# A change to a kernel

A Trainium2 kernel in Tile. Each change is traced through the code before it is run; then its result is given, and at the end why.

## The inputs

From the reference program:

~~~python
D_MODEL = 2048
BATCH = 1
SEQ = 256
DEPTH = 1
ATT_HEADS = 16
ATT_KV_HEADS = 2
HEAD_DIM = 64
ATT_WIDTH = ATT_HEADS * HEAD_DIM
KV_WIDTH = ATT_KV_HEADS * HEAD_DIM
GROUP = ATT_HEADS // ATT_KV_HEADS
WINDOW = 128
BLOCK = 128
ROT_DIM = HEAD_DIM // 4
ROPE_THETA = 500000.0
HG_HEADS = 8
HG_EXPAND = 128
HG_HEAD_V = 128
HG_F_WIDTH = HG_HEADS * HG_EXPAND
HG_V_WIDTH = HG_HEADS * HG_HEAD_V
CHUNK = 64
N_LB = DEPTH + 1
FFN_HIDDEN = ((8 * D_MODEL // 3 + 255) // 256) * 256
N_MOD = 6
IN_COLS = ATT_WIDTH + 2 * KV_WIDTH + 2 * HG_F_WIDTH + 2 * HG_V_WIDTH + 2 * D_MODEL
EPS = 1e-6
PLE_DIM = 256
ATT_HEAD_DIM = 64
ATT_WIDTH_2 = D_MODEL // 2
ATT_HEADS_2 = ATT_WIDTH_2 // ATT_HEAD_DIM
BAND_CHUNKS = 9
MAX_REL_DIST = 256
GLA_HEADS = 4
GLA_WIDTH = D_MODEL // 2
GLA_DV = GLA_WIDTH // GLA_HEADS
GLA_KEY_WIDTH = GLA_WIDTH // 2
GLA_DK = GLA_KEY_WIDTH // GLA_HEADS
GLA_GATE_RANK = 16
GLA_GATE_TAU = 16.0
MIX_WIDTH = ATT_WIDTH_2 + GLA_WIDTH
D_FF = 5632
CONV_WIDTH = 3
def setup_inputs(seed=0):
    out = dict(first_inputs(seed))
    for name, value in second_inputs(seed + 1).items():
        if name != "x":
            out[name + "_2"] = value
    return out
def setup_inputs(seed=0):
    import zlib
    import numpy as np
    out = dict(_drawn_inputs(seed))
    spreads = {}
    factors = {'attn_sinks': 2.68,
     'hg_lower_bounds': 3.502,
     'gla_norm_w_2': 3.563,
     'b_ffn_conv_2': 4.668,
     'norm_ple_w_2': 27.221,
     'att_rel_bias_2': 3.854}
    for name, (base, spread) in spreads.items():
        noise = np.random.default_rng([zlib.crc32(name.encode()), seed]).standard_normal(out[name].shape)
        drawn = base * np.exp(spread * noise) if base else spread * noise
        out[name] = __import__('jax').numpy.asarray(drawn.astype(out[name].dtype))
    for name, factor in factors.items():
        out[name] = (out[name] * factor).astype(out[name].dtype)
    return out
~~~

## The kernel

This version passes the check below. Parts that the changes do not touch are left out, as marked.

~~~python
from contextlib import ExitStack
import numpy as np
import concourse.bass as bass
import concourse.tile as tile
from concourse import mybir
F32 = mybir.dt.float32
F32R = mybir.dt.float32r
I32 = mybir.dt.int32
U8 = mybir.dt.uint8
AF = mybir.ActivationFunctionType
ALU = mybir.AluOpType
AX = mybir.AxisListType
PSUM = bass.MemoryType.PSUM
D = 2048
T = 256
KD = D // 128
# ... lines 17 to 22 stand in the diff
def _r(a, n):
    return list(range(a, a + n))
def _split(name, w, kts, blocks):
    out, c = [], 0
    for j, n in enumerate(blocks):
        out.append((f"{name}{j}", w, _r(128 * c, 128 * n), kts, "A" if n == 4 else "C"))
        c += n
    return out
def _ffn(name, w_up, w_down):
    out = []
    for pi, (t0, nt) in enumerate(PARTS):
        for i in range(nt // 2):
            c = 128 * (t0 + 2 * i)
            out.append((f"{name}u{t0 // 2 + i}", w_up, _r(c, 256) + _r(FF + c, 256), _r(0, KD), "A"))
        out += _split(f"{name}d{pi}_", w_down, _r(t0, nt), COLS_DOWN if pi == len(PARTS) - 1 else (4, 4, 4, 4))
    return out
def _groups():
    g = []
# ... lines 41 to 63 stand in the diff
    g += _ffn("f", "w_ffn_in", "w_ffn_out")
    def w2(name, c, n, form="A"):
        g.append((name, "w_in_2", _r(c, n), al, form))
    w2("qk", 3072, 1024, "C")
    w2("lr", 6144, 128)
    w2("vg0", 4096, 512, "B")
    w2("vg1", 4608, 512, "B")
    for j in range(2):
        w2(f"ka{j}", 1024 + 512 * j, 512, "C")
        w2(f"qa{j}", 512 * j, 512, "C")
        w2(f"va{j}", 2048 + 512 * j, 512, "B")
    w2("rg0", 5120, 512, "C")
    w2("rg1", 5632, 512, "C")
    g += _split("p", "w_out_2", _r(0, 4) + _r(8, 8) + _r(4, 4), COLS)
    g += _ffn("s", "w_ffn_up_2", "w_ffn_down_2")
    g += _split("pg", "w_ple_gate_2", al, COLS)
    return g
# ... lines 81 to 90 stand in the diff
            hus.append((gi, kts[a:a + nk], (0, len(cols)), a == 0, a + nk >= len(kts)))
    return hus
def _pack_weights(inputs):
    groups, hus = _groups(), _half_units()
    out = np.empty((len(hus) // 2, 128, 2048), np.float32)
    mats = {}
    for i, (gi, kts, rng, _, _) in enumerate(hus):
        name, w, cols, _, _ = groups[gi]
        cols = cols[rng[0]:rng[1]]
# ... lines 100 to 106 left out
        blk = out[i // 2, :, 1024 * (i % 2):1024 * (i % 2) + 1024].reshape(128, len(kts), n)
        runs, s = [], 0
        for e in range(1, n + 1):
            if e == n or cols[e] != cols[e - 1] + 1:
                runs.append((s, e))
                s = e
        for j, kt in enumerate(kts):
# ... lines 114 to 123 left out
_o = 0
for _n, _c in _VECS:
    _VOFF[_n] = _o
    _o += _c
NV = _o
EARLY = 4
LATE = 20
CHUNKS = ((0, 4), (4, 4), (8, 4), (12, 2), (14, 2))
OUTS = ((0, 2), (2, 2), (4, 4), (8, 4), (12, 4))
LEVELS = (1, 2, 4, 8, 16, 32)
def _consts():
    p = np.arange(128)
    f = np.arange(256)
# ... lines 137 to 170 left out
def _pack(inputs):
    a = {k: np.asarray(v) for k, v in inputs.items()}
    vec = np.empty((128, NV), np.float32)
    for n, c in _VECS:
        v = a[n].reshape(-1, 128)
        vec[:, _VOFF[n]:_VOFF[n] + c] = v.T
    ada = np.ascontiguousarray(a["w_ada"][0].T).reshape(96, 128, 2048)
    xT = np.ascontiguousarray(a["x"][0].T.reshape(KD, 128, T).transpose(1, 0, 2))
    pT = np.ascontiguousarray(a["p_2"][0, 0].T.reshape(2, 128, T).transpose(1, 0, 2))
    cf, cu = _consts()
    return {
        "x": xT, "p": pT, "c": a["c"].reshape(1, D), "pos": a["positions"].reshape(1, T),
# ... lines 183 to 186 left out
_SHAPES = {
    "x": (128, KD, T), "p": (128, 2, T), "c": (1, D), "pos": (1, T), "ada": (96, 128, 2048),
# ... lines 189 to 191 left out
class Tiles:
    def __init__(self, model, name, width, dt=F32):
        self.model, self.name, self.width, self.dt = model, name, width, dt
        self.per = 1024 // width
        self.slots = {}
    def __getitem__(self, kt):
        i = kt // self.per
        if i not in self.slots:
            self.slots[i] = self.model.slot(self.name, self.dt).rearrange("p (k c) -> p k c", c=self.width)
        return self.slots[i][:, kt % self.per, :]
class Model:
    def __init__(self, ctx, tc, ins, out, dbg=None):
# ... lines 204 to 211 left out
        self.mp = pool("mp", 1)
        self.pst = pool("pst", 8, space=PSUM)
        self.n = 0
        self.bgq = []
# ... lines 216 to 222 stand in the diff
    def t(self, tag="t", shape=(128, 256), dt=F32, **k):
        return self.tp.tile(list(shape), dt, tag=tag, name=self.nm(tag), **k)
    def m(self, tag, shape, dt=F32, bufs=1):
        return self.mp.tile(list(shape), dt, tag=tag, name=self.nm(tag), bufs=bufs)
    def slot(self, name, dt=F32):
# ... lines 228 to 233 stand in the diff
        return self.pst.tile([128, 512], F32, tag="st", name=self.nm("mi"))
    def act(self, out, in_, func=AF.Copy, **k):
        self.nc.scalar.activation(out=out, in_=in_, func=func, **k)
    def tt(self, out, a, b, op):
        self.nc.vector.tensor_tensor(out=out, in0=a, in1=b, op=op)
    def add(self, out, a, b):
        self.tt(out, a, b, ALU.add)
    def mul(self, out, a, b):
        self.tt(out, a, b, ALU.mult)
    def sub(self, out, a, b):
# ... lines 244 to 259 left out
    def split(self, dst, kt, src):
        d = dst[kt]
        self.act(d[:, 0:256], src)
        self.sub(d[:, 256:512], src, d[:, 0:256].bitcast(F32))
    def splits(self, dst, kts, srcs):
        for kt, s in zip(kts, srcs):
            self.act(dst[kt][:, 0:256], s)
        for kt, s in zip(kts, srcs):
            self.sub(dst[kt][:, 256:512], s, dst[kt][:, 0:256].bitcast(F32))
    def lin(self, ps, out=None):
        if out is None:
            out = self.t()
        if self.form == "C":
# ... lines 273 to 276 left out
        self.add(out, ps[:, 0:256], lo)
        return out
    def rstd_from(self, ps, dim, out):
        sq = self.t()
        self.act(sq, ps, AF.Sqrt, scale=1.0 / dim, bias=self.eps)
        self.nc.vector.reciprocal(out, sq)
    def first_norm(self, c1):
        self.crow = [self.slot("crow") for _ in range(2)]
        sq = []
        for i in range(4):
            sq.append(self.slot("sq"))
            self.act(sq[i], self.xt.slots[i].rearrange("p k c -> p (k c)"), AF.Square)
            r = self.misc()
# ... lines 290 to 292 left out
            if i:
                self.add(sq[0], sq[0], sq[i])
        s = sq[0]
        self.add(s[:, 0:512], s[:, 0:512], s[:, 512:1024])
        self.add(s[:, 0:256], s[:, 0:256], s[:, 256:512])
        self.rstd_from(self.col_sum(s[:, 0:256]), D, self.rstd)
    def load_x(self, i):
# ... lines 300 to 302 left out
        self.nc.sync.dma_start(self.xt.slots[i], self.ins["x"][:, 4 * i:4 * i + 4, :])
    def setup(self):
# ... lines 305 to 314 left out
        pos = self.slot("pos", I32)[:, 0:T]
        nc.sync.dma_start(pos, ins["pos"].to_broadcast([128, T]))
# ... lines 317 to 328 left out
        self.cu = self.cst.tile([128, NCU], U8, name="cu")
        self.ST = [self.cst.tile([128, 256], F32, name=f"ST{i}") for i in range(2)]
        self.scr = self.dram.tile([4, 128, 1024], F32, name="scr")
# ... lines 332 to 338 stand in the diff
        self.cui = [self.slot("cu", I32)[:, 0:NCU // 2] for _ in range(2)]
        for i in range(2):
            nc.sync.dma_start(self.cui[i], ins["cu"][:, NCU // 2 * i:NCU // 2 * (i + 1)])
# ... lines 342 to 345 left out
    def plan(self):
        self.groups, self.hus = _groups(), _half_units()
        self.gidx = {g[0]: i for i, g in enumerate(self.groups)}
        gstart = {}
        for i, h in enumerate(self.hus):
            if h[2]:
                gstart[self.groups[h[0]][0]] = i
        at = {}
        def spread(units, a, b):
# ... lines 355 to 378 stand in the diff
                self.loads.append((kind, i))
            elif kind == "h" and i % 2 == 0:
                self.loads.append((kind, i // 2))
        self.lp = self.early = self.flying = self.sp = 0
        self.raw, self.conv = {}, {}
        self.cv_done = 0
        self.hd = {}
    def load_ahead(self):
        while self.lp < len(self.loads):
            kind, i = self.loads[self.lp]
            early = kind == "a" and (i < 32 or i in self.late)
            if early:
# ... lines 391 to 393 left out
                r = [self.slot("ada") for _ in range(2)]
                for n in range(2):
                    self.nc.sync.dma_start(r[n], self.ins["ada"][i, :, 1024 * n:1024 * n + 1024])
            else:
# ... lines 398 to 400 left out
                t = self.rawp.tile([128, 2048], F32, tag="raw", name=self.nm("raw"))
                self.nc.sync.dma_start(t, self.ins["ada" if kind == "a" else "w"][i])
                r = [t[:, 0:1024], t[:, 1024:2048]]
            self.raw[(kind, i)] = r
            self.lp += 1
    def do_ada(self, u):
# ... lines 407 to 409 left out
        ttr(r[0], r[0], self.crow[0], 1.0, self.vcol("b_ada", u), ALU.mult, ALU.add, acc)
        ttr(r[1], r[1], self.crow[1], 1.0, acc, ALU.mult, ALU.add, self.mod[:, u:u + 1])
# ... lines 412 to 421 left out
    def do_conv(self, i):
        r = self.raw[("h", i // 2)][i % 2]
        hi, lo = self.conv[i]
        self.sub(lo, r, hi.bitcast(F32))
# ... lines 426 to 428 left out
    def convert_to(self, i):
        while self.cv_done <= min(i, len(self.hus) - 1) and self.sp < len(self.seq):
            kind, k = self.seq[self.sp]
            self.load_ahead()
            if kind == "a":
                self.do_ada(k)
            elif kind == "p":
                self.conv_high(k)
            elif kind == "t":
                self.start_tile(k)
            elif kind == "u":
# ... lines 440 to 445 left out
    def do_mm(self, i):
        gi, kts, rng, first, last = self.hus[i]
        name, _, cols, allk, form = self.groups[gi]
        nc_ = rng[1] - rng[0]
# ... lines 450 to 473 stand in the diff
            for b in range(nb):
                ps = bank[n]
                n += 1
                for j, kt in enumerate(kts):
                    st = first and j == 0
                    en = last and j == len(kts) - 1
                    xt = rt[kt]
                    if f == "B":
                        xh, xl = xt[:, 128 * b:128 * b + 128], xt[:, 256 + 128 * b:384 + 128 * b]
                        self.mm(ps, xh, hi[:, j, c0:c0 + 512], st, False)
# ... lines 484 to 487 left out
                    if f == "A":
                        self.mm(ps, wh, xt, st, False)
                        self.mm(ps[:, 0:256], wl, xt[:, 0:256], False, en)
                    else:
                        self.mm(ps, wh, xt[:, 0:256], st and b % 2 == 0, False)
                        self.mm(ps, wh, xt[:, 256:512], False, False)
                        self.mm(ps, wl, xt[:, 0:256], False, en)
    def bank(self, misc=False):
        if misc:
            return self.misc()
        return self.pst.tile([128, 512], F32, tag="st", name=self.nm("st"))
    def later(self, d, fn, *a):
        self.pending.append([d, lambda: fn(*a)])
    def bg_step(self):
# ... lines 502 to 504 left out
        todo = [p for p in q if p[0] <= 0]
        self.pending = [p for p in q if p[0] > 0]
        for p in todo:
            p[1]()
        while self.bgq:
            kind = self.bgq[0][0]
            stag = {"att": 2, "att2": 4, "hgrn": 11, "gla": 8, "misc": 99}[kind]
            if any(a[0] == kind and a[2] < stag for a in self.active):
                break
            self.active.append(self.bgq.pop(0) + [0])
        for a in list(self.active):
            try:
                next(a[1])
                a[2] += 1
            except StopIteration:
                self.active.remove(a)
    def ensure(self, cond):
        while not cond():
            assert self.bgq or self.active or self.pending
            self.bg_step()
    def bg_drain(self):
        self.ensure(lambda: not (self.bgq or self.active or self.pending))
    def run(self):
        self.plan()
        self.setup()
# ... lines 530 to 536 stand in the diff
                self.before(name)
            if name == "p0" and kts[0] == 4:
# ... lines 539 to 545 stand in the diff
    def before(self, name):
        pre = name.rstrip("0123456789_")
        if pre in ("q", "kv", "qh", "ga", "g", "gh", "fu", "su", "qk", "lr", "vg", "ka", "qa", "va", "rg", "pg"):
            self.rhs = self.h
        if pre == "ya":
            if name == "ya0":
                self.ensure(lambda: self.att_done == 8)
            self.rhs = self.attn
        elif pre == "yh":
            if name == "yh0":
                self.ensure(lambda: self.hg_done == 8)
            self.rhs = self.ohl
        elif name == "o0":
            self.rhs = self.mhl
            for i in range(4):
                self.later(4 + 4 * i, self.load_x, i)
            self.later(6, self.load_p)
        elif name == "o3":
            self.split_p()
        elif name == "pp0":
            self.rhs = self.phl
        elif name == "fu0":
            self.pre_ffn()
            self.rhs = self.h
        elif pre in ("fd", "sd"):
            self.rhs = self.hid
        elif name == "qk":
            self.post_ffn()
            self.rhs = self.h
        elif name == "rg0":
            pass
        elif name == "p0":
            self.ensure(lambda: self.att2_done >= 4)
            self.rhs = self.yhl
# ... lines 580 to 585 stand in the diff
        self.form = self.groups[self.gidx[name]][4]
        self.nb = len(self.groups[self.gidx[name]][2]) // 128
        getattr(self, "af_" + pre)(name[len(pre):], ps)
    def square_to(self, acc, src, first):
        if first:
            self.act(acc, src, AF.Square)
        else:
            sq = self.t()
            self.act(sq, src, AF.Square)
            self.add(acc, acc, sq)
    def col_sum(self, acc):
        r = self.misc()
        self.mm(r[:, 0:256], self.ones, acc)
        return r[:, 0:256]
    def start_tile(self, kt):
# ... lines 601 to 606 left out
        self.mul(n, self.x(kt), self.rstd)
        self.stt(G, self.mod[:, 16 + kt:17 + kt], 1.0, self.vcol("g_pre_mix", kt), ALU.add, ALU.mult)
# ... lines 609 to 613 left out
    def start_low(self):
        d, h = self.start_h
        self.sub(d[:, 256:512], h, d[:, 0:256].bitcast(F32))
    def norm_tile(self, kt, G, shift):
        n = self.t()
        self.mul(n, self.x(kt), self.rstd)
# ... lines 620 to 623 left out
        self.sub(d[:, 256:512], h, d[:, 0:256].bitcast(F32))
    def lower_bounds(self):
# ... lines 626 to 630 left out
        self.sub(w[:, 1, :], l0, w[:, 0, :])
        self.sub(w[:, 2, :], l1, w[:, 0, :])
        self.act(w[:, 1:3, :], w[:, 1:3, :], AF.Exp)
        self.add(w[:, 0, :], w[:, 1, :], w[:, 2, :])
        self.nc.vector.reciprocal(w[:, 0, :], w[:, 0, :])
        self.mul(self.lb, w[:, 1, :], w[:, 0, :])
        self.ts(self.omlb, self.lb, -1.0, ALU.mult, 1.0, ALU.add)
    def rope_tables(self, pos):
        V = [self.slot("v") for _ in range(2)]
        W = [self.slot("w") for _ in range(2)]
        s = self.slot("s")
        alo, pf, rr, w = (s[:, 256 * i:256 * i + 256] for i in range(4))
        ahi = self.m("X", (128, 256), F32R, bufs=4)
        ang = alo
        self.nc.vector.tensor_copy(pf, pos)
        self.ts(ang, pf, self.invf, ALU.mult)
        self.nc.vector.tensor_copy(ahi, ang)
        self.sub(alo, ang, ahi.bitcast(F32))
        inv2pi = 0.15915494309189535
        cs, rem = [], inv2pi
        for _ in range(4):
# ... lines 652 to 654 left out
            cs.append(float(c))
# ... lines 656 to 659 left out
        def frac(dst, v, k):
            self.ts(k, v, magic, ALU.add)
            self.ts(k, k, magic, ALU.subtract)
            self.sub(dst, v, k)
# ... lines 664 to 666 left out
        frac(V[0], V[0], W[0])
        yield
        frac(V[1][:, 0:768], V[1][:, 0:768], W[1][:, 0:768])
        yield
        self.add(V[0][:, 256:1024], V[0][:, 256:1024], V[1][:, 0:768])
        self.add(V[0][:, 0:512], V[0][:, 0:512], V[0][:, 512:1024])
        self.add(rr, V[0][:, 0:256], V[0][:, 256:512])
        yield
# ... lines 675 to 681 stand in the diff
            frac(rr, rr, k)
            self.ts(w, rr, 6.283185307179586, ALU.mult)
            self.ts(w, w, lim, ALU.min, -lim, ALU.max)
            self.act(dst, w, AF.Sin)
            yield
        self.ts(self.cos, self.cos, self.rm, ALU.mult, self.rm1, ALU.add)
    def rope(self, src, dst):
        r = self.misc()
        self.mm(r[:, 0:256], self.rot, src)
        a = self.t()
        self.mul(a, r[:, 0:256], self.sin)
# ... lines 693 to 707 stand in the diff
        k, v = self.t("sum", bufs=4), self.t("sum", bufs=4)
        self.act(k, ps[0])
        self.act(v, ps[1])
        def f():
            self.rope(k, self.kr[0])
            r = self.misc()
# ... lines 714 to 716 left out
        def g():
            r = self.misc()
            self.mm(r[:, 0:256], self.swap, self.kr[0])
            self.act(self.kr[1], r[:, 0:256])
            self.attn = self.hls("att")
            self.att_done = 0
            self.bgq[0:0] = [["att", self.attention1(i)] for i in range(8)]
# ... lines 724 to 730 stand in the diff
            self.tt(v(mx), v(mx), sk, ALU.max)
            self.tt(v(w[:, 1, :]), sk, v(mx), ALU.subtract)
        self.ts(w[:, 0, :], mx, -1.0, ALU.mult)
        return w
    def softmax_exp(self, lm, w, nh, sink=None):
        if sink is not None:
            self.act(w[:, 1, :], w[:, 1, :], AF.Exp)
        for h in range(nh):
            for t in range(2):
                sl = lm[:, h, 0:256] if t == 0 else lm[:, h, 256:384]
                c = 2 * h + t
                self.act(sl, sl, AF.Exp, bias=w[:, 0, c:c + 1], accum_out=w[:, 2, c:c + 1])
    def softmax_den(self, w, sink=None):
        if sink is not None:
            self.add(w[:, 2, :], w[:, 2, :], w[:, 1, :])
        self.nc.vector.reciprocal(w[:, 3, :], w[:, 2, :])
    def p_transpose(self, P):
        PT = self.m("PT", (128, 2, 384))
        for e in range(2):
            r = self.misc()
# ... lines 751 to 754 left out
    def pv(self, PT, vfun, d):
        o = self.misc()
        cols = (slice(128, 256), slice(128, 256), slice(0, 128))
        for n in range(3):
            for e in range(2):
                self.mm(o[64 * e:64 * e + 64, cols[n]], vfun(e, n % 2), PT[:, e, 128 * n:128 * n + 128], n == 0, n > 0)
# ... lines 761 to 768 stand in the diff
            r = self.misc()
            g = (2 * i + e) // 8
            kk = self.kr[0 if e == g else 1][64 * e:64 * e + 64, :]
            q = self.qT[i][64 * e:64 * e + 64, :]
            self.mm(r[:, 0:256], q[:, 128:256], kk)
            self.mm(r[:, 256:384], q[:, 0:128], kk[:, 0:128], False)
            ttr(lm[:, e, 0:256], r[:, 0:256], self.band, 0.125, -3.0e38, ALU.add, ALU.max, mx[:, 2 * e:2 * e + 1])
            ttr(lm[:, e, 256:384], r[:, 256:384], self.band[:, 128:256], 0.125, -3.0e38, ALU.add, ALU.max,
                mx[:, 2 * e + 1:2 * e + 2])
        w = self.softmax_max(mx, 2, sink)
        yield
        self.softmax_exp(lm, w, 2, sink)
        yield
        self.softmax_den(w, sink)
        for e in range(2):
# ... lines 784 to 789 stand in the diff
        def vfun(e, tt):
            g = (2 * i + e) // 8
            return self.vn[:, tt, 64 * g:64 * g + 64]
        self.pv(PT, vfun, self.attn[i])
        self.att_done += 1
        if self.dbg and i == 7:
            for n in range(4):
                self.dbg(f"attn{n}", self.attn.slots[n])
    def af_st(self, rest, ps):
        self.fT = self.f32s("fT")
        self.iv = [self.slot("iv").rearrange("p (a c) -> p a c", a=2) for _ in range(2)]
# ... lines 801 to 807 stand in the diff
        for j in range(2):
            for tt in range(2):
                self.act(self.iv[j][:, tt, :], self.gps2[2 * j + tt])
# ... lines 811 to 820 stand in the diff
        ST = self.ST[h % 2]
        X = self.m("X", (128, 512), bufs=4)
        F = self.m("F1", (128, 256))
        self.act(F, sig, AF.Identity, scale=self.omlb[:, h:h + 1], bias=self.lb[:, h:h + 1])
        self.mul(X[:, 0:256], q, F)
# ... lines 826 to 829 left out
        def up(X, F, m):
# ... lines 831 to 837 left out
            self.mul(G, ap(F, 0, [[2, n]]), ap(F, 1, [[2, n]]))
# ... lines 839 to 844 left out
        def put(r, off, m):
            li = LEVELS.index(m)
            self.nc.vector.copy_predicated(
                ST.rearrange("p (b two m) -> p b two m", two=2, m=m)[:, :, 1, :],
                self.cu[:, 128 * li:128 * li + 128].rearrange("p (b m) -> p b m", m=m),
                r[:, off:off + 128].rearrange("p (b m) -> p b m", m=m))
        def put_diag(r):
            self.nc.vector.copy_predicated(ST, self.cu[:, 768:1024], r[:, 256:512])
# ... lines 853 to 858 left out
        r = self.misc()
# ... lines 860 to 871 left out
        r = self.misc()
# ... lines 873 to 880 left out
        r = self.misc()
# ... lines 882 to 886 left out
        r = self.misc()
# ... lines 888 to 893 left out
        S = self.m("S", (128, 3, 128))
        vs = self.iv[h // 4][:, :, 128 * (h % 4):128 * (h % 4) + 128]
        ra = self.misc()
        rb = self.misc()
# ... lines 898 to 900 left out
        self.nc.vector.tensor_copy(S[:, 0, :], ra[:, 0:128])
        self.stt(S[:, 1, :], S[:, 0, :], F64[:, 1:2], rb[:, 0:128], ALU.mult, ALU.add)
        self.stt(S[:, 2, :], S[:, 1, :], F64[:, 2:3], ra[:, 128:256], ALU.mult, ALU.add)
        yield
        yield
        o = self.misc()
        for p in range(2):
            self.mm(o[:, 128 * p:128 * p + 128], vs[:, p, :], ST[:, 128 * p:128 * p + 128], p == 0, False)
        for c in range(1, 4):
            self.mm(o[:, 64 * c:64 * c + 64], S[:, c - 1, :], X64[:, 64 * c:64 * c + 64], False, c == 3)
        osb = self.fT[h]
        self.act(osb, o[:, 0:256])
        sq = self.t()
        self.act(sq, o[:, 0:256], AF.Square)
        yield
        r = self.misc()
        self.mm(r[:, 0:256], self.ones, sq)
# ... lines 918 to 922 left out
        self.mul(osb, osb, rs)
        if self.dbg and h == 7:
            for n in range(2):
                self.dbg(f"oh{n}", self.fT.slots[n])
        while h not in self.gates:
            yield
# ... lines 929 to 937 stand in the diff
            self.gh = self.f32s("gh")
        for b in range(4):
# ... lines 940 to 949 stand in the diff
            self.ohl = self.hls("ohl")
            self.gate = self.f32s("gate")
        for b in range(4):
            self.act(self.gate[4 * j + b], ps[b], AF.Sigmoid)
            self.gates.append(4 * j + b)
    def hg_out(self, h):
        g = self.gate[h]
        self.stt(g, self.fT[h], self.vcol("hg_norm", 0), g, ALU.mult, ALU.mult)
        self.split(self.ohl, h, g)
    def af_yh(self, rest, ps):
        j = int(rest)
# ... lines 961 to 963 left out
        for b in range(4):
            w = self.t("sum", bufs=4)
            ws.append(w)
            self.mul(w, ps[b], self.gh[4 * j + b])
            self.later(1, self.add, w, w, self.mg[4 * j + b])
        for b in (0, 2):
            self.later(2 + b // 2, self.splits, self.mhl, [4 * j + b, 4 * j + b + 1], ws[b:b + 2])
    def y_sum(self, kt, y):
        if kt == 0:
            self.acc = self.m("k1", (128, 256), bufs=5)
            self.ysq = []
# ... lines 975 to 981 stand in the diff
    def gains(self, gate0, gname):
        self.gg = self.m("gg", (128, 16))
        self.mul(self.gg, self.mod[:, gate0:gate0 + 16], self.vcols(gname, 0, 16))
    def y_rstd(self):
        r = self.misc()[:, 0:256]
        self.mm(r, self.ones, self.acc, True, False)
        for n, sq in enumerate(self.ysq):
            self.mm(r, self.ones, sq, False, n == len(self.ysq) - 1)
        self.rstd_from(r, D, self.rstd)
    def af_o(self, rest, ps):
# ... lines 992 to 994 left out
        for b in range(self.nb):
            self.lin(ps[b], self.ys[self.kt0 + b])
        for b in range(self.nb):
# ... lines 998 to 1000 left out
            else:
                self.later(2 + b // 2, self.y_sum, kt, self.ys[kt])
        if self.kt0 == 8:
            self.later(4, self.warm, AF.Sqrt)
    def residual(self, kts):
        a, n = kts[0], len(kts)
        y = self.ys.slots[a // 4][:, a % 4:a % 4 + n, :]
        x = self.xt.slots[a // 4][:, a % 4:a % 4 + n, :]
# ... lines 1009 to 1015 stand in the diff
        self.splits(self.phl, [0, 1], [self.pT[:, kt, :] for kt in range(2)])
    def warm(self, func):
        w = self.m("warm", (128, 1))
        self.act(w, self.one, func)
    def af_pp(self, rest, ps):
        j = int(rest)
# ... lines 1022 to 1027 left out
        if j == 0:
            for a, n in CHUNKS:
                self.residual(_r(a, n))
            self.G = self.m("G", (128, 16))
            self.stt(self.G, self.mod[:, 64:80], 1.0, self.vcols("g_pre_ffn", 0, 16), ALU.add, ALU.mult)
            self.xsq = {}
        else:
            self.x1_squares(j - 1)
            if self.dbg and j == 3:
                for i in range(4):
                    self.dbg(f"x1_{i}", self.xt.slots[i])
    def pp_out(self, j, ps):
        st = self.slot("pps").rearrange("p (k t) -> p k t", k=4)
        for b in range(4):
            self.act(st[:, b, :], ps[b])
        self.nc.sync.dma_start(self.scr[j].rearrange("p (k t) -> p k t", k=4), st)
    def x1_squares(self, i):
        a, n = CHUNKS[i]
        sq = self.slot("sq").rearrange("p (k c) -> p k c", c=256)
        self.act(sq[:, 0:n, :], self.xt.slots[a // 4][:, a % 4:a % 4 + n, :], AF.Square)
        for k in range(n):
            self.xsq[a + k] = sq[:, k, :]
    def pre_ffn(self):
        r = self.misc()
# ... lines 1052 to 1054 left out
        for kt in range(KD):
            self.mm(r[:, 0:256], self.ones, self.xsq[kt], kt == 0, kt == KD - 1)
# ... lines 1057 to 1060 left out
        pair = lambda p: range(2 * p, 2 * p + 2) if p < KD // 2 else ()
        def norm(p):
            for kt in pair(p):
                self.mul(n[kt], self.x(kt), self.rstd)
        def modulate(p):
            for kt in pair(p):
# ... lines 1067 to 1069 left out
        def low(p):
            for kt in pair(p):
                self.sub(self.h[kt][:, 256:512], hh.pop(kt), self.h[kt][:, 0:256].bitcast(F32))
# ... lines 1073 to 1079 left out
        for p in range(KD // 2):
            if p < 3:
                stage(p)
            else:
                self.later(p - 2, stage, p)
    def hid_put(self, tile_i, src):
        self.split(self.hid, tile_i, src)
    def af_fu(self, rest, ps):
        i = int(rest)
# ... lines 1089 to 1091 left out
        ss = [self.lin(ps[b], self.t("sum", bufs=4)) for b in range(4)]
        def f():
            for b in range(2):
                self.act(ss[b], ss[b], AF.Silu)
            for b in range(2):
                self.mul(ss[b], ss[b], ss[2 + b])
# ... lines 1098 to 1144 left out
        for kt in range(KD):
# ... lines 1146 to 1197 left out
    def gla(self, h):
        q, k = self.qg[h], self.kg[h]
        ST = self.ST[h % 2]
# ... lines 1201 to 1203 left out
        W = self.m("X", (128, 512), bufs=4)
# ... lines 1205 to 1229 left out
        X = E[:, 256:512]
        self.mul(X, k, X)
        yield
        yield
        r = self.misc()
        for p in range(2):
            self.mm(r[:, 128 * p:128 * p + 128], X[:, 128 * p:128 * p + 128], Y[:, 128 * p:128 * p + 128], p == 0)
        r2 = self.misc()
# ... lines 1238 to 1242 left out
        self.nc.vector.copy_predicated(ST, self.cu[:, 1024:1280], r[:, 0:256])
        yield
        S = self.slot("Sg")[:, 0:768].rearrange("p (a b) -> p a b", a=3)
        vs = self.vg[h // 2][:, :, 256 * (h % 2):256 * (h % 2) + 256]
        ra = self.misc()
        rb = self.misc()
# ... lines 1249 to 1252 left out
        self.nc.vector.tensor_copy(S[:, 0, :], ra[:, 0:256])
        self.stt(S[:, 1, :], S[:, 0, :], dec[:, 1:2], rb[:, 0:256], ALU.mult, ALU.add)
        self.stt(S[:, 2, :], S[:, 1, :], dec[:, 2:3], ra[:, 256:512], ALU.mult, ALU.add)
        yield
        yield
        o = self.misc()
        for e in range(2):
            for p in range(2):
                self.mm(o[:, 256 * e + 128 * p:256 * e + 128 * p + 128], vs[:, p, 128 * e:128 * e + 128],
                        ST[:, 128 * p:128 * p + 128], e == 0 and p == 0, False)
            for c in range(1, 4):
                self.mm(o[:, 256 * e + 64 * c:256 * e + 64 * c + 64], S[:, c - 1, 128 * e:128 * e + 128],
# ... lines 1265 to 1267 left out
        sq = self.m("X", (128, 512), bufs=4)
        self.act(sq, o, AF.Square)
        yield
        yield
        r = self.misc()
        self.mm(r[:, 0:256], self.ones, sq[:, 0:256], True, False)
        self.mm(r[:, 0:256], self.ones, sq[:, 256:512], False, True)
# ... lines 1275 to 1279 left out
        for e in range(2):
            self.mul(self.og[2 * h + e], self.og[2 * h + e], rs)
        if self.dbg and h == 3:
            for n in range(2):
                self.dbg(f"og{n}", self.og.slots[n])
        self.gla_done += 1
    def af_ka(self, rest, ps):
# ... lines 1287 to 1289 left out
    def af_qa(self, rest, ps):
# ... lines 1291 to 1293 left out
    def af_va(self, rest, ps):
        j = int(rest)
# ... lines 1296 to 1304 left out
        self.bgq += [["att2", self.attention2(j, i, self.qa[i], self.ka[i], va)] for i in range(4)]
    def bias_load(self, pair):
        src = self.ins["bias"]
        cs = []
        for h in (2 * pair, 2 * pair + 1):
            c = self.m("k1", (128, 256), bufs=5)
            self.nc.sync.dma_start(c, bass.AP(tensor=src.tensor, offset=src.offset + 513 * h + 129,
                                              ap=[[1, 128], [1, 256]]))
            self.nc.gpsimd.memset(c[0:64, 0:64], NEG)
# ... lines 1314 to 1321 stand in the diff
            r = self.misc()
            kk = kt[64 * e:64 * e + 64, :]
            q = qt[64 * e:64 * e + 64, :]
            self.mm(r[:, 0:256], q[:, 128:256], kk)
            self.mm(r[:, 256:384], q[:, 0:128], kk[:, 128:256], False)
            ttr(lm[:, e, 0:256], r[:, 0:256], bias[e], 1.0, -3.0e38, ALU.add, ALU.max, mx[:, 2 * e:2 * e + 1])
            ttr(lm[:, e, 256:384], r[:, 256:384], bias[e][:, 0:128], 1.0, -3.0e38, ALU.add, ALU.max,
                mx[:, 2 * e + 1:2 * e + 2])
        w = self.softmax_max(mx, 2)
# ... lines 1331 to 1333 left out
        self.softmax_exp(lm, w, 2)
# ... lines 1335 to 1337 left out
        for e in range(2):
            self.act(P[:, e, 255::-1], lm[:, e, 0:256], AF.Copy, scale=w[:, 3, 2 * e:2 * e + 1])
            self.act(P[:, e, 383:255:-1], lm[:, e, 256:384], AF.Copy, scale=w[:, 3, 2 * e + 1:2 * e + 2])
# ... lines 1341 to 1350 left out
        if self.dbg and self.att2_done == 8:
            for n in range(4):
                self.dbg(f"ya2_{n}", self.yhl.slots[n])
    def af_rg(self, rest, ps):
        j = int(rest)
# ... lines 1356 to 1358 left out
        for b in range(4):
            kt = 4 * j + b
            s = self.t("sum", bufs=4)
            self.rmul(s, ps[b])
            self.later(2, self.act, s, s, AF.Silu)
            self.later(3 + b // 2, self.stt, s, self.og[kt], self.vcol("gla_norm_w_2", kt % 2), s, ALU.mult, ALU.mult)
            ss.append(s)
        for b in (0, 2):
            self.later(4 + b // 2, self.splits, self.yhl, [8 + 4 * j + b, 9 + 4 * j + b], ss[b:b + 2])
    def x_tile(self, kt, s, gname):
        self.add(self.x(kt), self.x(kt), s)
        self.later(1, self.h_tile, gname, kt)
        self.later(2 + kt % 4, self.x_square, kt)
    def af_p(self, rest, ps):
        if self.kt0 == 0:
            self.new_h()
        for b in range(self.nb):
            kt = self.kt0 + b
            s = self.lin(ps[b], self.t("sum", bufs=4))
            self.later(1, self.x_tile, kt, s, "norm_ffn_w_2")
        if kt == KD - 1:
            self.later(7, self.x_rstd)
            if self.dbg:
                self.later(7, lambda: [self.dbg(f"x3_{i}", self.xt.slots[i]) for i in range(4)])
    def af_su(self, rest, ps):
        i = int(rest)
        if 2 * i in [p[0] for p in PARTS]:
            self.hid = self.hls("hid")
        ss = [self.lin(ps[c], self.t("sum", bufs=4)) for c in range(4)]
        bi = [2 * i, 2 * i + 1, 44 + 2 * i, 45 + 2 * i]
        us, aa = [], []
        def tap(c, o):
            self.stt(aa[c], us[c][:, o:o + 256], self.vcol("w_ffn_conv_2", 88 * o + bi[c]), aa[c], ALU.mult, ALU.add)
        def w1():
            for c in range(4):
                u = self.m("X", (128, 512), bufs=4)[:, 0:258]
                us.append(u)
                self.nc.gpsimd.memset(u[:, 0:2], 0.0)
# ... lines 1397 to 1403 stand in the diff
        def w3():
            for c in range(2):
                tap(c, 1)
# ... lines 1407 to 1413 left out
        def w5():
            for b in range(2):
                self.mul(aa[b], aa[b], aa[2 + b])
# ... lines 1417 to 1419 left out
        for d, f in zip((1, 2, 3, 4, 5, 5), (w1, w2, w3, w4, w5, w6)):
            self.later(d, f)
    def af_sd(self, rest, ps):
        end = int(rest.split("_")[0]) == len(PARTS) - 1
        if end and self.kt0 == 0:
            self.new_h()
            self.pps = self.f32s("pp")
            for a in range(4):
                self.pps[4 * a]
                self.nc.sync.dma_start(self.pps.slots[a], self.scr[a].rearrange("p (k t) -> p k t", k=4))
        for b in range(self.nb):
            kt = self.kt0 + b
            s = self.lin(ps[b], self.t("sum", bufs=4))
            if end:
                self.later(1, self.x_tile, kt, s, "norm_ple_w_2")
            else:
                self.later(1, self.add, self.x(kt), self.x(kt), s)
        if end and kt == KD - 1:
            self.later(7, self.x_rstd)
            if self.dbg:
                self.later(7, lambda: [self.dbg(f"x4_{i}", self.xt.slots[i]) for i in range(4)])
    def af_pg(self, rest, ps):
        kts = _r(self.kt0, self.nb)
        ss = [self.t("sum", bufs=4) for _ in kts]
        for s, p in zip(ss, ps):
            if self.form == "C":
# ... lines 1446 to 1448 left out
        def w1(form=self.form):
            for s in ss:
                if form != "C":
                    self.rmul(s, s)
            for s in ss:
                self.act(s, s, AF.Sigmoid)
            if kts[-1] == KD - 1:
                self.warm(AF.Sqrt)
        def w2():
            for kt, s in zip(kts, ss):
                self.mul(s, s, self.pps[kt])
            for kt, s in zip(kts, ss):
                self.add(self.x(kt), self.x(kt), s)
        def w3():
            if kts[0] == 0:
                self.acc = self.m("k1", (128, 256), bufs=5)
                self.ysq = []
            for kt in kts:
                x = self.x(kt)
# ... lines 1468 to 1474 stand in the diff
            self.later(d, f)
    def finish(self):
        self.bg_drain()
        self.y_rstd()
        for a, n in OUTS:
            x = self.xt.slots[a // 4][:, a % 4:a % 4 + n, :]
# ... lines 1481 to 1486 left out
def kernel(**inputs):
# ... lines 1488 to 1491 left out
    for name, a in _pack(inputs).items():
        arrays[f"in_{name}_dram"] = a
        args[name] = nc.dram_tensor(f"in_{name}_dram", a.shape, mybir.dt.from_np(a.dtype), kind="ExternalInput").ap()
    out = nc.dram_tensor("out_0_dram", (128, KD, T), F32, kind="ExternalOutput").ap()
# ... lines 1496 to 1499 left out
    return np.ascontiguousarray(got.transpose(2, 1, 0).reshape(1, T, D))
~~~

## The check

Each version is built for the chip and then run in the instruction-level simulator with its race detector on. The run must end, and the outputs must be finite and agree with the reference within bounds. A version can fail by a data race, a semaphore race, a deadlock, NaN or inf, wrong values, a read of memory that it has not written, or a refusal by the build. The simulator fills memory that was never written with NaN and refuses most reads of bytes that still belong to an earlier tile. Tile gives a tile its slot at its first write; tiles of one tag take their slots in the order in which the code first writes them, while other ready work may be reordered; a deadlock over slots is found when the kernel is built.

## Change 1, to the kernel above

~~~diff
--- before.py
+++ after.py
@@ -17,6 +17,8 @@
 FF = 5632
 EPS = 1e-6
 PARTS = ((0, 10), (10, 10), (20, 12), (32, 12))
+KSA = 8
+ORDER = "qh0 kv q0 q1 qh1 g0 ga0 ga1 ya0 ga2 ya1 ga3 ya2 ya3 g1 gh0 gh1 gh2 yh0 gh3 yh1 yh2 yh3"
 COLS = (4, 4, 4, 2, 1, 1)
 COLS_DOWN = (4, 4, 4, 2, 2)
 NEG = -1.0e30
@@ -41,23 +43,20 @@
     al = _r(0, KD)
     def w1(name, c, n, form="A"):
         g.append((name, "w_in", _r(c, n), al, form))
+    g.append(("sa", "w_in", _r(1280, 1024) + _r(0, 1024), _r(0, KSA), "T"))
     w1("st", 2304, 1024, "S")
     g[-1][2].extend(_r(3328, 1024))
-    w1("qh0", 1280, 512, "C")
-    w1("q0", 0, 512, "C")
-    w1("q1", 512, 512, "C")
-    w1("kv", 1024, 256, "C")
-    w1("qh1", 1792, 512, "C")
-    w1("g0", 4352, 512, "C")
-    for j in range(4):
-        w1(f"ga{j}", 5376 + 512 * j, 512, "C")
-        g.append((f"ya{j}", "w_attn_proj", _r(512 * j, 512), _r(0, 8), "C"))
-    w1("g1", 4864, 512, "C")
-    for j in range(5):
-        if j < 4:
-            w1(f"gh{j}", 7424 + 512 * j, 512, "C")
-        if j > 0:
-            g.append((f"yh{j - 1}", "w_hgrn_proj", _r(512 * (j - 1), 512), _r(0, 8), "C"))
+    for name in ORDER.split():
+        j = int(name.lstrip("gayhqkv") or 0)
+        if name[:2] in ("ya", "yh"):
+            w = {"ya": "w_attn_proj", "yh": "w_hgrn_proj"}[name[:2]]
+            g.append((name, w, _r(512 * j, 512), _r(0, 8), "C"))
+        elif name[0] == "q":
+            g.append((name, "w_in", _r((1280 if name[1] == "h" else 0) + 512 * j, 512), _r(KSA, KD - KSA), "C"))
+        elif name == "kv":
+            w1(name, 1024, 256, "C")
+        else:
+            w1(name, {"g": 4352, "ga": 5376, "gh": 7424}[name.rstrip("0123")] + 512 * j, 512, "C")
     g += _split("o", "w_out", al, COLS)
     for j in range(4):
         g.append((f"pp{j}", "w_ple_proj_2", _r(512 * j, 512), _r(0, 2), "C"))
@@ -81,10 +80,10 @@
 def _half_units():
     hus = []
     for gi, (name, w, cols, kts, form) in enumerate(_groups()):
-        if form == "S":
+        if form in "ST":
             for kt in kts:
                 for h in range(2):
-                    hus.append((gi, [kt], (1024 * h, 1024 * h + 1024), kt == 0, kt == KD - 1))
+                    hus.append((gi, [kt], (1024 * h, 1024 * h + 1024), kt == kts[0], kt == kts[-1]))
             continue
         nk = 1024 // len(cols)
         for a in range(0, len(kts), nk):
@@ -216,7 +215,8 @@
         self.active = []
         self.pending = []
         self.hg_done = self.gla_done = 0
-        self.sg = {}
+        self.pairs = {}
+        self.roped = 0
     def nm(self, s):
         self.n += 1
         return f"{s}_{self.n}"
@@ -228,6 +228,9 @@
         return self.s4.tile([128, 1024], dt, tag="s4", name=self.nm(name))
     def f32s(self, name):
         return Tiles(self, name, 256)
+    def pair(self, tiles, kt):
+        tiles[kt]
+        return tiles.slots[kt // 4].rearrange("p k c -> p (k c)")[:, 256 * (kt % 4):256 * (kt % 4) + 512]
     def hls(self, name):
         return Tiles(self, name, 512, F32R)
     def misc(self):
@@ -332,7 +335,8 @@
         for s in self.ST:
             nc.gpsimd.memset(s, 0.0)
         self.rope_gen = self.rope_tables(pos)
-        next(self.rope_gen)
+        for _ in range(4):
+            next(self.rope_gen)
         self.first_norm(c1)
     def load_masks(self):
         nc, ins = self.nc, self.ins
@@ -355,24 +359,31 @@
             for n, u in enumerate(units):
                 i = a + (b - a) * n // len(units)
                 at.setdefault(i, []).append(u)
+        tile_at = {}
         for kt in range(KD):
-            at[2 * kt] = [kt, 16 + kt]
+            if kt < KSA:
+                tile_at[2 * kt] = kt
+                at[2 * kt] = [kt, 16 + kt]
+            else:
+                tile_at[2 * KSA + 2 * kt] = kt
+                at[2 * KSA + 4 * (kt - KSA)] = [kt]
+                at[2 * KSA + 4 * (kt - KSA) + 2] = [16 + kt]
         nb = gstart["pp0"] - 8
-        spread(_r(32, 48), gstart["q0"], nb)
+        spread(_r(32, 48), gstart["qh1"], nb)
         spread(_r(80, 16), gstart["fu1"], gstart["fu11"])
         self.late = [u for i in range(gstart["yh0"] + LATE, nb) for u in at.get(i, []) if u >= 32]
         self.seq = []
         for i in range(len(self.hus)):
-            st = i < 2 * KD
+            st = i - i % 2 in tile_at
             if st and i % 2 == 0:
                 self.seq += [("p", i), ("p", i + 1)]
             self.seq += [("a", u) for u in at.get(i, [])]
             if st and i % 2 == 0:
-                self.seq.append(("t", i // 2))
+                self.seq.append(("t", tile_at[i]))
             self.seq += [] if st else [("p", i)]
             self.seq.append(("h", i))
             if st and i % 2:
-                self.seq.append(("u", i // 2))
+                self.seq.append(("u", 0))
         self.loads = []
         for kind, i in self.seq:
             if kind == "a":
@@ -450,24 +461,27 @@
         hi, lo = self.conv.pop(i)
         hi = hi.rearrange("p (k c) -> p k c", c=nc_)
         lo = lo.rearrange("p (k c) -> p k c", c=nc_)
-        if form == "S":
-            sub = [("C", 0, 8)] if rng[0] == 0 else [("B", 0, 2), ("B", 512, 2)]
+        if form in "ST":
+            sub = [("C", 0, 8)] if rng[0] == 0 or form == "T" else [("B", 0, 2), ("B", 512, 2)]
         else:
             sub = [(form, 0, nc_ // 128 if form != "B" else 2)]
         if first:
             gps = []
+            pairs = []
+            self.pairs[1 if form in "ST" and rng[0] else 0] = pairs
             for f, c0, nb in sub:
                 if f == "C":
                     for b in range(0, nb, 2):
                         ps = self.bank()
+                        pairs.append(ps)
                         gps += [ps[:, 0:256], ps[:, 256:512]][:nb - b]
                 else:
                     gps += [self.bank(misc=(form == "S" and c0 == 512)) for _ in range(nb)]
-            if form == "S" and rng[0]:
+            if form in "ST" and rng[0]:
                 self.gps2 = gps
             else:
                 self.gps = gps
-        bank = self.gps2 if form == "S" and rng[0] else self.gps
+        bank = self.gps2 if form in "ST" and rng[0] else self.gps
         rt = self.rhs
         n = 0
         for f, c0, nb in sub:
@@ -530,7 +544,8 @@
         for i, (gi, kts, rng, first, last) in enumerate(self.hus):
             self.convert_to(i)
             name, form = self.groups[gi][0], self.groups[gi][4]
-            if form == "S":
+            half = last
+            if form in "ST":
                 first = first and rng[0] == 0
                 last = last and rng[0] > 0
             if first:
@@ -539,7 +554,10 @@
                 self.ensure(lambda: self.att2_done == 8)
             self.convert_to(i + 3)
             self.do_mm(i)
-            if last:
+            if form == "T":
+                if half:
+                    self.keep(rng[0] // 1024)
+            elif last:
                 self.after(name, self.gps)
             self.bg_step()
         self.finish()
@@ -580,6 +598,16 @@
         elif name == "su0" or name == "pg0":
             self.h = self.hn
             self.rhs = self.h
+    def keep(self, half):
+        if half == 0:
+            self.qh = self.f32s("qh")
+            for b in range(0, 8, 2):
+                self.act(self.pair(self.qh, b), self.pairs[0][b // 2])
+            return
+        self.qT = self.f32s("qT")
+        for b in range(0, 8, 2):
+            self.act(self.pair(self.qT, b), self.pairs[1][b // 2])
+        self.bgq.append(["misc", self.rope_gen])
     def after(self, name, ps):
         pre = name.rstrip("0123456789_")
         self.kt0 = self.groups[self.gidx[name]][2][0] // 128
@@ -675,7 +703,7 @@
         self.cos = self.m("k1", (128, 256), bufs=5)
         self.sin = self.m("k1", (128, 256), bufs=5)
         lim = 3.1415925
-        k = W[0][:, 0:256]
+        k = pf
         for dst, turn in ((self.sin, 0.0), (self.cos, 0.25)):
             if turn:
                 self.ts(rr, rr, turn, ALU.add)
@@ -693,15 +721,17 @@
         b = self.t()
         self.mul(b, src, self.cos)
         self.add(dst, a, b)
+    def rope_q(self, q):
+        self.rope(q, q)
+        self.roped += 1
     def af_q(self, rest, ps):
         j = int(rest)
-        if j == 0:
-            self.qT = self.f32s("qT")
-        for b in range(4):
-            self.act(self.qT[4 * j + b], ps[b])
+        for b in range(0, 4, 2):
+            q = self.pair(self.qT, 4 * j + b)
+            self.add(q, self.pairs[0][b // 2], q)
         for b in range(4):
             q = self.qT[4 * j + b]
-            self.later(1 + b, self.rope, q, q)
+            self.later(1 + b, self.rope_q, q)
     def af_kv(self, rest, ps):
         self.kr = [self.m("k1", (128, 256), bufs=5) for _ in range(2)]
         self.vn = self.m("k1", (128, 256), bufs=5).rearrange("p (a b) -> p a b", a=2)
@@ -724,7 +754,7 @@
         self.later(1, f)
         self.later(2, g)
     def softmax_max(self, mx, nh, sink=None):
-        w = self.m("smw", (128, 4, 2 * nh), bufs=3)
+        w = self.m("smw", (128, 4, 2 * nh), bufs=4)
         if sink is not None:
             sk = sink.unsqueeze(2).to_broadcast([128, nh, 2])
             v = lambda a: a.rearrange("p (h t) -> p h t", t=2)
@@ -761,8 +791,10 @@
         self.act(d[:, 0:256], o[:, 0:256])
         self.sub(d[:, 256:512], o[:, 0:256], d[:, 0:256].bitcast(F32))
     def attention1(self, i):
-        lm = self.m("lm", (128, 2, 384), bufs=2)
-        mx = self.m("mx", (128, 4), bufs=2)
+        while self.roped <= i:
+            yield
+        lm = self.m("lm", (128, 2, 384), bufs=3)
+        mx = self.m("mx", (128, 4), bufs=3)
         sink = self.sink[:, 2 * i:2 * i + 2]
         ttr = self.nc.vector.tensor_tensor_reduce
         for e in range(2):
@@ -784,6 +816,7 @@
             for t, sl in ((0, lm[:, e, 0:256]), (1, lm[:, e, 256:384])):
                 c = 2 * e + t
                 self.ts(sl, sl, w[:, 3, c:c + 1], ALU.mult)
+        yield
         yield
         PT = self.p_transpose(lm)
         yield
@@ -801,7 +834,6 @@
         self.load_masks()
         for i in range(2):
             self.later(4 + i, self.act, self.cu[:, NCU // 2 * i:NCU // 2 * (i + 1)], self.cui[i])
-        self.bgq.append(["misc", self.rope_gen])
         self.later(2, self.lower_bounds)
         for b in range(8):
             self.act(self.fT[b], ps[b], AF.Sigmoid)
@@ -811,10 +843,11 @@
     def af_qh(self, rest, ps):
         j = int(rest)
         if j == 0:
-            self.qh = self.f32s("qh")
             self.gates = []
-        for b in range(4):
-            self.act(self.qh[4 * j + b], ps[b], AF.Silu)
+        for b in range(0, 4, 2):
+            q = self.pair(self.qh, 4 * j + b)
+            self.add(q, self.pairs[0][b // 2], q)
+            self.act(q, q, AF.Silu)
         self.bgq += [["hgrn", self.hgrn(h)] for h in range(4 * j, 4 * j + 4)]
     def hgrn(self, h):
         sig, q = self.fT[h], self.qh[h]
@@ -929,9 +962,11 @@
         self.hg_out(h)
         self.hg_done += 1
     def af_ga(self, rest, ps):
+        j = int(rest)
+        if j == 0:
+            self.mg = self.f32s("mg")
         for b in range(4):
-            self.sg[b] = self.t("sg", bufs=4)
-            self.act(self.sg[b], ps[b], AF.Sigmoid)
+            self.act(self.mg[4 * j + b], ps[b], AF.Sigmoid)
     def af_gh(self, rest, ps):
         j = int(rest)
         if j == 0:
@@ -940,10 +975,8 @@
             self.act(self.gh[4 * j + b], ps[b], AF.Sigmoid)
     def af_ya(self, rest, ps):
         j = int(rest)
-        if j == 0:
-            self.mg = self.f32s("mg")
         for b in range(4):
-            self.mul(self.mg[4 * j + b], ps[b], self.sg[b])
+            self.mul(self.mg[4 * j + b], ps[b], self.mg[4 * j + b])
     def af_g(self, rest, ps):
         j = int(rest)
         if j == 0:
@@ -975,7 +1008,7 @@
         if kt < 12:
             self.square_to(self.acc, y, kt == 0)
         else:
-            sq = self.t("sg", bufs=4)
+            sq = self.t("sum", bufs=4)
             self.act(sq, y, AF.Square)
             self.ysq.append(sq)
         self.act(y, y, AF.Copy, scale=self.gg[:, kt:kt + 1])
@@ -1009,7 +1042,7 @@
         self.tt(y, y, self.rstd.unsqueeze(1).to_broadcast([128, n, 256]), ALU.mult)
         self.add(x, x, y)
     def load_p(self):
-        self.pT = self.m("lm", (128, 2, 256), bufs=2)
+        self.pT = self.m("lm", (128, 2, 256), bufs=3)
         self.nc.sync.dma_start(self.pT, self.ins["p"])
     def split_p(self):
         self.phl = self.hls("phl")
@@ -1314,8 +1347,8 @@
             cs.append(c)
         self.bias[pair] = cs
     def attention2(self, j, i, qt, kt, va):
-        lm = self.m("lm", (128, 2, 384), bufs=2)
-        mx = self.m("mx", (128, 4), bufs=2)
+        lm = self.m("lm", (128, 2, 384), bufs=3)
+        mx = self.m("mx", (128, 4), bufs=3)
         ttr = self.nc.vector.tensor_tensor_reduce
         bias = self.bias.pop(4 * j + i)
         for e in range(2):
@@ -1397,7 +1430,7 @@
                 self.rmul(u[:, 2:258], ss[c])
         def w2():
             for c in range(4):
-                a = self.t("sg", bufs=4)
+                a = self.t("sum", bufs=4)
                 aa.append(a)
                 self.act(a, us[c][:, 2:258], AF.Identity, scale=self.vcol("w_ffn_conv_2", 176 + bi[c]),
                          bias=self.vcol("b_ffn_conv_2", bi[c]))
@@ -1468,7 +1501,7 @@
                 if kt < 14:
                     self.square_to(self.acc, x, kt == 0)
                 else:
-                    self.ysq.append(self.t("sg", bufs=4))
+                    self.ysq.append(self.t("sum", bufs=4))
                     self.act(self.ysq[-1], x, AF.Square)
                 self.act(x, x, AF.Copy, scale=self.vcol("final_norm_w_2", kt))
         for d, f in zip((1, 2, 2) if kts[0] >= 14 else (1, 2, 3), (w1, w2, w3)):
~~~

### Trace

**Step 1. The hunks, in order.**
- Constants: `KSA`, `ORDER`.
- `_groups`: adds `sa` (2048 columns, kts 0..7, form "T"); `q*`/`qh*` keep kts 8..15; groups reordered.
- `_half_units`: "T" split like "S", first/last taken from `kts`.
- `__init__`: `pairs`, `roped`. New `pair()`.
- `setup`: four steps of `rope_gen`.
- `plan`: `tile_at`, new places for ada units and tile starts.
- `do_mm`: PSUM banks for "T", `pairs`. `run`: `keep`.
- `keep`: writes `qh`, `qT` (tag s4), queues `rope_gen`.
- `rope_tables`: `k = pf`. `af_q`, `af_qh`: add PSUM pairs.
- `smw` 3 to 4, `lm` and `mx` 2 to 3; attention1 waits on `roped` and gets one more `yield`.
- `af_ga` writes `mg`, `af_ya` multiplies it in place.
- Tag "sg" becomes "sum" in `y_sum`, `af_su`, `af_pg`.

**Step 2. Weight count and columns.** `sa` gives 8*2 = 16 half units. Four q groups fall from 8 to 4 half units, so 16 go. The total and the packed `w` shape stay equal. Half 0 holds columns 1280..2303 (qh0 at 1280, qh1 at 1792), half 1 holds 0..1023 (q0, q1). `keep(0)` fills `qh` and `keep(1)` fills `qT`, which matches. Parsing: `"kv".lstrip("gayhqkv")` is empty, so 0; "gh3" gives 7424+1536. The row ranges 0..7 and 8..15 are disjoint and complete.

**Step 3. Tile starts.** `st` begins at unit 16, with kt k at 16+2k. `tile_at[2*KSA + 2*kt]` for kt 8 is 32 and for kt 15 is 46, both the first use in `st`. Ada unit 8 sits at 16 and unit 24 at 18; the last, 15 and 31, sit at 44 and 46. In `seq` at 46 the "a" entry comes before "t", so `mod` is written before `start_tile(15)`. "u" follows "h" of the odd unit; `convert_to(i + 3)` before `do_mm(i)` with i even passes `cv_done` = i+2, so `start_low` has been traced. Is the raw block loaded when "p" at 32 asks? Only ada unit 12 precedes it in `loads` beyond finished ones. The limits in `load_ahead` are left out, but the early demand is thinner than in the first 16 units.

**Step 4. PSUM in `sa`.** Half 0 takes 4 banks and half 1 takes 4, so all 8 of `pst` are held. Does anything call `misc()` during units 0..15? `rope_gen` does not, and the printed part of `start_tile` does not. The misc tiles of `first_norm` come earlier in the tag's order. At unit 14 `keep(0)` releases four and at 15 `keep(1)` releases four; `st` then takes 4+2+2. Flags: `st and b % 2 == 0` marks the first matmul of each bank. The odd half of the bank finds clear bits and overwrites, the idiom the Trainium skill's PSUM page gives for two groups in one bank on disjoint columns. kts then accumulate. Sound.

**Step 5. Pair operands.** `pair(qh, 2)` is columns 512:1024 of the slot, 512 wide, matching `[128, 512]` banks. `self.add(q, self.pairs[0][b // 2], q)` has one PSUM input and one SBUF input, legal on VectorE. `pairs[0]` is replaced at the first unit of each group, so for q0 it holds q0's two banks. `st` with `rng[0]` goes to `pairs[1]`. The values are partial plus partial, then Silu, as needed.

**Step 6. Rope tables.** `pf` lies at s[:,256:512], `rr` at 512, `w` at 768: no overlap, and `pf` is dead by then. Three yields are printed before the sin/cos loop and two inside it, so four `next` calls cannot exhaust the generator. It is resumed at unit 15, ahead of `load_masks`. Does `self.rm` come from there? `invf` is already read in `setup`; the loads of `rm` and `rm1` are in left-out lines and remain open. `kv` comes over 30 units later, so `cos` and `sin` are ready. Tag k1 holds sin, cos, two `kr` and `vn`: 5 of 5.

**Step 7. Attention burst.** Let K be the last `kv` unit. `g` runs at K+1, and att i becomes active at K+1+2i. `af_q` for q0 is at K+4, so `roped` is 1 at K+4 and 4 at K+7. att0..att3 therefore start at K+4, 5, 6, 7. att0 scales at K+6, idles at K+7 and transposes `lm` at K+8. The fourth `lm` is thus written in code at K+7, before the last reader of the first. Is that a slot cycle?

**Step 8. Following it.** `lm3` waits for att0's transposes. Those need two misc banks, later in tag order than att3's two. While att3's banks are held, q1 holds 2 and rope one; hgrn's are transient. That is under 8, so the transposes get banks. `PT` has one slot and att0 is its first user. `smw` has 4 slots, and w3 is the fourth. The `mx` of att0 is read in `softmax_max` at once. Nothing att0 needs depends on `lm3`; its instructions are ready work that may pass the blocked write. No cycle. att4 and later start two steps apart and hold five steps, fitting three slots.

**Step 9. Does attention1 always get its q?** It needs `roped > i`; the `later` entries run inside `bg_step`, which `ensure` at ya0 also calls. All eight ropes end at K+11, so no endless loop.

**Step 10. Tag "sum", 4 slots.** `af_su`: ss takes 4, read by `rmul` in w1; aa takes the same slots in w2 and ends by d=5, that is four units after. The next `af_su` is 8 units on, and the first `af_sd` of a 10-tile part 5 units on: free in time. `y_sum` holds tiles 12..15, exactly 4, until `y_rstd`; no printed "sum" tile is written between (lines of `af_pp` are left out). `af_pg` holds two for kt 14 and 15 beside one ss: fits. `af_yh` ends within 3 units of its 4-unit spacing. `af_kv` uses two, before any other user.

**Step 11. Tag s4.** Roughly, late in `st` with loads ahead: xt 4, h 8, crow 2, ada 8, qh and qT 4, about 26. Before the change xt 4, h 8, crow 2, ada 8 and the rope's V and s 3 made about 25. The move of `k` off `W[0]` frees W. At ya0 the extra `mg` slot comes after qT is done. hgrn head 7 starts near K+81 and the gates of g1 come at K+76, so fT and gate are released around gh2. The pool's size is left out, but no stage looks much worse than the old start.

**Step 12. `mg` and gates.** ga0 writes mg 0..3, ya0 multiplies in place, ga1 writes 4..7, ya1 is later; each ga precedes its ya, and ya3 precedes yh0. `gates` is set at qh0 before g0. `hg_done == 8` is ensured at yh0, after g1.

**Step 13. Weighing.** No fault was found on printed lines. The riskiest new access is the first write of the fourth `lm`, closed by att0's transposes needing only free banks and `PT`. Left open are `rm`'s load and the s4 size. The forecast is a pass.

Verdict before the run: it passes the check (chance of passing: 77 in 100).

### Result

The version deadlocked.

~~~text
DeadlockException: Deadlock detected!
Tile lm_427_2458 (needed by I-2463, InstCustomDveAnt from kernel.py::807) is waiting for a slot of tag 'lm' of pool 'mp' (bufs=3); all of that tag's slots are held by lm_390_2263, lm_403_2323, lm_416_2394.
Tile raw_443_2545 (needed by I-2546, InstDMACopy from kernel.py::413) is waiting for a slot of tag 'raw' of pool 'raw' (bufs=3); all of that tag's slots are held by raw_381_2188, raw_397_2283, raw_423_2414.
If the tiles on a line above must be live at the same time, raise bufs= for their tag or give some of them another tag.
  line 1529, in kernel: with tile.TileContext(nc) as tc:
~~~

## Trying a fix

The first line is the fourth `lm` tile, lm_427: its first write, I-2463 on VectorE, finds all three slots held by lm_390, lm_403 and lm_416. With K the last `kv` unit, `roped` lets heads 0 to 3 start at K+4, 5, 6 and 7. The added `yield` moves head 0's `p_transpose` to K+8, one unit after lm_427 is needed. Step 8 relied on later work passing that write. Likely it does not: in bank order the transposes follow `rope` of `qT[4]`, whose input comes from a VectorE `add` traced after I-2463, and under the `tc.manual_schedule()` in `build` VectorE issues in written order. The raw_443 line likely follows, since the conversions use VectorE too. A repair must hold head i until head i-3 has read `lm`. `att_done` counts that, without a fourth 3 KiB slot.

~~~diff
--- before.py
+++ after.py
@@ -792,5 +792,5 @@
         self.sub(d[:, 256:512], o[:, 0:256], d[:, 0:256].bitcast(F32))
     def attention1(self, i):
-        while self.roped <= i:
+        while self.roped <= i or i - self.att_done > 2:
             yield
         lm = self.m("lm", (128, 2, 384), bufs=3)
~~~

Head 3 now starts at K+9, after head 0's `pv` in the same step, so every reuse of an `lm` slot follows its last reader in code. Heads 4 to 7 start at K+10, 11, 14 and 15, and all end by about K+20, before ya0. No space is added and older heads never wait on younger ones. The remaining risk is a fault hidden later, in tags `sum` or `s4` or in left-out lines. Chance of passing: 77 in 100.

The patched version passed the check.

The run confirms that holding head i until head i-3 has finished ends both waits; not which edge closed the cycle, and the patched version was not run on a chip. For the check it is a cure, with three slots and the early starts of heads 0 to 2 kept. Head 3 starts two units later, one more than the transposes require, and heads 4 and 6 one unit later. The unit numbers take `pending` to be counted down in the left-out lines 502 to 504. The plan's "must" was too strong: dropping the added `yield`, untested, would also put head 0's transposes before head 3's write in code, and the message names a larger `bufs`.

## Why change 1 failed

A slot is free only after the last use of the tile in it, so the tiles written before the first one's last use, in traced order, may not exceed `bufs` unless that use can really go ahead. The code gives the count: four against three. Before the change heads started at least two steps apart, with one `yield` fewer, and each head's transposes preceded the write that reused its slot, so two slots sufficed.

On a chip. The build stops while the instructions are being ordered, so no program exists and nothing reaches a chip.

The trace in hindsight. Step 7 had the right count: starts at K+4 to K+7 and the last read at K+8. Step 8 went wrong with "Nothing att0 needs depends on `lm3`; its instructions are ready work that may pass the blocked write." It checked banks, `PT` and `smw`, but not what stands before the transposes. It listed "q1 holds 2 and rope one" without asking which work frees them: `self.add(q, self.pairs[0][b // 2], q)` in `af_q`, which frees q1's two, is VectorE work traced after head 3's `ttr`. Reordering was taken as possible, though `tc.manual_schedule()` in `build` makes every engine issue in written order.

Step 13 repeats the error by calling that write closed. Step 9 is right that the Python loop ends, but that says nothing about slots. The patched version passed without touching the slot counts of step 10.

To carry over. When a change lets generators start closer together, or makes each hold a tile for more steps, recount how many tiles of each tag are written before the first one's last use in code order. If that exceeds `bufs`, do not close it on possible reordering without following every engine's earlier-traced work.
